# A change to a kernel

A Trainium2 kernel in raw Bass. Each change is traced through the code before it is run; then its result is given, and at the end why.

## The inputs

From the reference program:

~~~python
D_MODEL = 1024
BATCH = 1
SEQ = 512
DEPTH = 1
MEM_LEN = 256
EPS = 1e-6
SSD_INNER = 2 * D_MODEL
SSD_HEAD_DIM = 64
SSD_HEADS = SSD_INNER // SSD_HEAD_DIM
SSD_GROUPS = 4
SSD_HPG = SSD_HEADS // SSD_GROUPS
SSD_STATE = 128
SSD_CONV = 5
SSD_CHUNK = 128
SSD_XBC = SSD_INNER + 2 * SSD_GROUPS * SSD_STATE
ATTN_HEAD_DIM = 64
ATTN_Q_HEADS = D_MODEL // ATTN_HEAD_DIM
ATTN_KV_HEADS = 4
ATTN_GQA = ATTN_Q_HEADS // ATTN_KV_HEADS
ATTN_WIDTH = ATTN_Q_HEADS * ATTN_HEAD_DIM
ATTN_KV_WIDTH = ATTN_KV_HEADS * ATTN_HEAD_DIM
ATTN_WINDOW = 128
ATTN_BLOCK = 128
ROPE_THETA = 10000.0
XATTN_HEADS = 4
XATTN_HEAD_DIM = D_MODEL // XATTN_HEADS
FFN_HIDDEN = ((8 * D_MODEL + 3 * 256 - 1) // (3 * 256)) * 256
IN_SPLITS = (SSD_INNER, SSD_XBC, SSD_HEADS, SSD_HEADS, ATTN_WIDTH, ATTN_KV_WIDTH, ATTN_KV_WIDTH, 2 * D_MODEL)
IN_WIDTH = SSD_INNER + SSD_XBC + 2 * SSD_HEADS + ATTN_WIDTH + 2 * ATTN_KV_WIDTH + 2 * D_MODEL
D_MIX = D_MODEL
HGRN_W = D_MIX // 2
HGRN_HEADS = 4
def setup_inputs(seed=0):
    out = dict(first_inputs(seed))
    for name, value in second_inputs(seed + 1).items():
        if name != "x":
            out[name + "_2"] = value
    return out
def setup_inputs(seed=0):
    import zlib
    import numpy as np
    out = dict(_drawn_inputs(seed))
    spreads = {}
    factors = {'ssd_norm_g': 4.028,
     'attn_sink': 8.0,
     'norm_xattn_g': 8.0,
     'norm_mem_g': 8.0,
     'norm_ffn_g': 2.973,
     'ffn1_norm_2': 5.291,
     'mix_norm_2': 2.78,
     'lb_param_2': 8.0,
     'hgrn_out_norm_2': 8.0,
     'xattn_norm_2': 8.0,
     'mem_norm_2': 8.0,
     'ffn2_norm_2': 22.592,
     'final_norm_2': 8.077}
    for name, (base, spread) in spreads.items():
        noise = np.random.default_rng([zlib.crc32(name.encode()), seed]).standard_normal(out[name].shape)
        drawn = base * np.exp(spread * noise) if base else spread * noise
        out[name] = __import__('jax').numpy.asarray(drawn.astype(out[name].dtype))
    for name, factor in factors.items():
        out[name] = (out[name] * factor).astype(out[name].dtype)
    return out
~~~

## The kernel

This version passes the check below. Parts that the changes do not touch are left out, as marked.

~~~python
from contextlib import ExitStack
import concourse.bass as bass
from concourse import mybir
F32 = mybir.dt.float32
F32R = mybir.dt.float32r
I32 = mybir.dt.int32
ACT = mybir.ActivationFunctionType
ALU = mybir.AluOpType
AX = mybir.AxisListType
P = 128
S = 512
BASE = 17408
EPS = 1e-6
# ... lines 14 to 25 left out
    def up(self, engine, name, events, by):
        if name not in self.sems:
            self.sems[name] = self.make("s_" + name)
        self.count[name] = self.count.get(name, 0) + by
        for event in events:
            self.when[event] = (self.sems[name], self.count[name])
        if by == 1:
            self.latest[engine] = (self.sems[name], self.count[name])
        return self.sems[name], by
    def at(self, *event):
        if event not in self.when:
            assert not self.full, event
            return NONE
        return self.when[event]
# ... lines 40 to 45 left out
        self.engine, self.seen = engine, {}
    def wait_ge(self, sem, n):
        if n and self.seen.get(id(sem), 0) < n:
            self.seen[id(sem)] = n
            self.engine.wait_ge(sem, n)
# ... lines 51 to 58 left out
        self.tiles, self.use, self.n = tiles, {}, 0
        self.taken, self.uses = [-1] * len(tiles), [0] * len(tiles)
    def new(self, *key, among=None):
        i = min(among or range(len(self.tiles)), key=lambda i: self.taken[i])
        self.use[key] = i, self.uses[i]
        self.taken[i] = self.n
        self.uses[i] += 1
        self.n += 1
    def __call__(self, *key):
        return self.use[key], self.tiles[self.use[key][0]]
def build(nc, io, scr):
    with ExitStack() as ctx:
        names = [0]
        def at_kb(kb, shape, dt=F32, name="t"):
            names[0] += 1
            return nc.alloc_sbuf_tensor_at(f"{name}{names[0]}", shape, dt, offset=BASE + int(round(kb * 1024)))
        T = Counts(lambda name: ctx.enter_context(nc.semaphore(name)))
        at = T.at
        bank = [ctx.enter_context(nc.psum_tensor(f"bank{i}", [P, 512], F32)) for i in range(8)]
        NR, NH = 4, 4
        raw = [at_kb(4 * i, [P, 2, 512], name="raw") for i in range(NR)]
        whi = [at_kb(16 + 4 * i, [P, 2, 512], F32R, name="whi") for i in range(NH)]
        wlo = [at_kb(32 + 4 * i, [P, 2, 512], F32R, name="wlo") for i in range(NH)]
# ... lines 82 to 88 stand in the diff
        xh = at_kb(72, [P, 8, S], F32R, name="xh")
        xl = at_kb(88, [P, 8, S], F32R, name="xl")
        R = at_kb(112, [P, S], name="R")
# ... lines 92 to 94 left out
        Rn1, Rn2, Rn3 = small[:, 8:12], small[:, 12:16], small[:, 16:20]
# ... lines 96 to 99 left out
        ident, ones, trile, trige = (cst[:, i, :] for i in range(4))
# ... lines 101 to 157 left out
        osq = at_kb(203, [P, S], name="osq")
# ... lines 159 to 161 left out
        main, side = Ring(bank[0:4]), Ring(bank[4:8])
        tmp = Ring([at_kb(104 + i * 2, [P, S], name="T") for i in range(4)])
        zb = Ring([at_kb(kb, [P, S], name="zb") for kb in (154, 156)])
        W = Ring([at_kb(182 + 2 * i, [P, S], name="W") for i in range(3)])
        def V(name, i=0, n=1):
            o = VEC[name] + i
            return vec[:, o:o + n]
        def free(ring, name, use):
            i, n = use
            return at(name, "free", (i, n - 1)) if n else NONE
# ... lines 172 to 177 left out
        def chunk(c):
            return slice(c * P, (c + 1) * P)
# ... lines 180 to 233 left out
        OPERAND = {n: (X8h, X8l) for n in ("mix", "xat", "fa", "fb", "mix2", "xat2", "fc")}
# ... lines 235 to 240 left out
        OPERAND["hfa"] = OPERAND["hfb"] = OPERAND["hfc"] = [h[:] for h in hh], [h[:] for h in hl]
        OPERAND["w2"] = [w[:] for w in wh], [w[:] for w in wl]
# ... lines 243 to 248 stand in the diff
        def step(kind, *args):
            if kind == "mark":
                pay()
            ORDER.append((kind, args))
# ... lines 253 to 255 left out
        def load_to(j):
            while loaded[0] < min(j, NS):
                step("load", loaded[0])
                loaded[0] += 1
# ... lines 260 to 320 left out
        def gemm(name, evict, last=None):
            g = G[name]
            for j, i in enumerate(g["ids"]):
                split_to(i + 3)
                if last and i == g["ids"][-1]:
                    drain(last)
# ... lines 327 to 336 left out
        def square(tag, k):
            tmp.new("sq", tag, k)
            step("square", tag, k)
# ... lines 340 to 346 stand in the diff
                    step("mark", f"R{tag}")
                    step("spread", tag)
                aged.append(second if lag == 1 else lambda: second)
            return first
        def residual(tag, base):
            def evict(m):
                k = base + m
                step("residual", tag, k)
                if tag != "fin":
# ... lines 356 to 361 stand in the diff
        step("vec")
# ... lines 363 to 370 stand in the diff
            step("x_lo", "mix", k)
            if k % 2:
                split_to(k // 2 + 1)
        step("tables")
        for j in range(3):
# ... lines 376 to 382 stand in the diff
            side.new("spread", "mix")
            step("mark", "Rmix")
            step("spread", "mix")
            step("turn_tables")
        jobs.append(lambda: [square("mix", 6), square("mix", 7)] and (lambda: first_rms))
# ... lines 388 to 414 left out
        def attention():
            for i in range(17):
                here, last = i < 16, i - 1
# ... lines 418 to 442 left out
                if k == 3:
                    side.new("pt", last, 2)
                    step("p_turn", last, 2)
                    yield
                    step("pt_out", last, 2)
                yield
                if i:
                    side.new("pv", last)
                    step("pv", last)
                if here:
# ... lines 453 to 458 stand in the diff
        step("conv_weights")
        def ev_conv(j):
# ... lines 461 to 528 left out
        def post():
# ... lines 530 to 532 left out
            def square():
# ... lines 534 to 687 left out
        def cross(tag, out):
# ... lines 689 to 708 left out
            first = start(heads((0, 1)), 2)
            gemm(f"xq{tag}1", lambda m: step("xq_out", tag, 4 + m))
            drain(first)
# ... lines 712 to 719 left out
        def ffn(tag, out):
            if tag == "fb":
# ... lines 722 to 729 stand in the diff
                        step("mark", "Rfb2")
                        step("spread", "fb2")
                        def scale():
                            tmp.new("R1")
                            side.new("spread", "fb")
                            step("mark", "Rfb")
                            step("spread", "fb")
                            step("x_scaled")
                        return scale
                    aged.append(both)
# ... lines 740 to 853 left out
        gemm("ho0", residual("xat2", 0), last=rec)
        settle()
        gemm("ho1", residual("xat2", 4))
        cross(2, "fc")
# ... lines 858 to 868 stand in the diff
        for k in range(8):
            step("out", k)
        assert ready[0] == NS and not (jobs or aged or beside or delayed or owed)
        SUMS = {tag: (acc, S) for tag in ("mix", "xat", "fa", "fb", "mix2", "xat2", "fc", "fin")}
        SUMS.update({"fb2": (R, S), "m1": (macc, 256), "m2": (macc, 256), "h": (osq, S)})
        RNS = {tag: (Rn1, 1.0 / 1024) for tag in ("xat", "fa", "fb", "xat2", "fc", "fin")}
        RNS.update({"mix": (Rn, 1.0 / 1024), "mix2": (Rn, 1.0 / 1024), "m1": (Rmn, 1.0 / 1024), "m2": (Rmn, 1.0 / 1024),
                    "h": (small[:, 20:24], 1.0 / 128)})
        RES = {"mix": (None, None, "mix"), "xat": ("bs", None, "xat"), "fa": ("heads1", None, "ffn"),
               "fb": ("fad", None, "both"), "mix2": ("fbd", 0.5, "mix_2"), "xat2": ("rec", None, "xat_2"),
               "fc": ("heads2", None, "ffn2_2"), "fin": ("fcd", 0.5, None)}
        SUM_OF = {"xat": "mo", "fa": "xo1", "fb": "fad", "mix2": "fbd", "xat2": "ho", "fc": "xo2", "fin": "fcd"}
# ... lines 881 to 887 stand in the diff
                return stg[(j // 4) % 2][:, j % 4, :]
            return BT[:, j - 16, :] if j < 20 else CT[:, j - 20, :]
        def tensor(e, w):
            def up(name, *events):
                return T.up("pe", name, events, 1)
            def mm(out, l, r, start, stop, skip=False):
                return e.matmul(out, l, r, start=start, stop=stop, skip_group_check=skip)
            def weight_tile(name, j, m):
# ... lines 896 to 901 left out
                last = i == g["ids"][-1]
# ... lines 903 to 905 left out
                for kk in range(2):
                    k = slots[i][1] + kk
                    first = j == 0 and kk == 0
# ... lines 909 to 925 left out
            def column_sums(b, sums, width):
                for c in range(width // P):
                    ins = mm(b[:, c:c + 1], sums[:, chunk(c)], ones[:, 0:1], True, True)
                return ins
            def rms(*tag):
                u, b = side("rms", *tag)
# ... lines 932 to 950 stand in the diff
                for r in (2 * pair, 2 * pair + 1):
                    h = 4 * kv + r
# ... lines 953 to 957 left out
                    mm(b[:, 0:(k1 - k0) * P], q[b0:b0 + 64, h // 2, chunk(n)], kdup[b0:b0 + 64, kv, k0 * P:k1 * P],
                       True, True).then_inc(*up("scores", ("scores", i, r)))
            def p_turn(i, j):
# ... lines 961 to 963 left out
                w.wait_ge(*at("p norm", i))
                for r in range(4):
                    ins = e.transpose(b[:, chunk(r)], p[:, r, chunk(j)], ident)
                ins.then_inc(*up("p_turn", ("p turn", i, j)))
# ... lines 968 to 985 left out
            def dt_turn():
# ... lines 987 to 990 left out
                w.wait_ge(*at("cst"))
# ... lines 992 to 1010 left out
            def state_(g, i):
# ... lines 1012 to 1016 left out
                mm(b[:], BN[:, g, chunk(c)], xw[i % 2][:], True, True).then_inc(*up("state", ("state", g, i)))
# ... lines 1018 to 1025 left out
            def difference():
                u, b = side("dT")
                w.wait_ge(*free(side, "side", u))
                w.wait_ge(*at("cst"))
# ... lines 1030 to 1059 left out
            def across_(g, c, d):
# ... lines 1061 to 1063 left out
                mm(b[:], CT[:, g, chunk(c)], (HF, HB)[d][c][:], True, True).then_inc(*up("off", ("off", g, c, d)))
# ... lines 1065 to 1072 left out
            def x_scores(tag, h, half):
# ... lines 1074 to 1081 left out
                ins.then_inc(*up("x_scores", ("x scores", tag, h, half)))
# ... lines 1083 to 1115 left out
            def ke_turn(h):
# ... lines 1117 to 1121 left out
                ins.then_inc(*up("h_tail", ("ke turn", h)))
            def h_states(h):
# ... lines 1124 to 1129 left out
                ins.then_inc(*up("h_tail", ("h states", h)))
            def h_read(h):
# ... lines 1132 to 1136 left out
                for c in range(4):
                    ins = mm(o[:, chunk(c)], vi[:, c, chunk(h)], SC[h % 2][:, c, :], True, c == 0)
                    if c:
                        ins = mm(o[:, chunk(c)], state[c][:], qb_[:, chunk(c)], False, True)
                ins.then_inc(*up("h_tail", ("h read", h)))
# ... lines 1142 to 1150 stand in the diff
                    "h_read": h_read, "h_rms": lambda h: rms("h", h), "h_spread": h_spread}
            for kind, args in ORDER:
                if kind == "mark":
                    T.mark("pe", args[0])
                elif kind in does:
                    does[kind](*args)
        def scalar(e, w):
            def up(name, *events):
                return T.up("act", name, events, 1)
            def copy(out, in_, scale=None):
# ... lines 1161 to 1168 stand in the diff
                n = sum(x[2] for x in pieces)
                w.wait_ge(*at("load", i))
                if i >= NH:
                    w.wait_ge(*at("w used", i - NH))
                copy(whi[i % NH][:, :, 0:n], raw[i % NR][:, :, 0:n]).then_inc(*up("w_hi", ("w hi", i)))
            def x_split(tag, k):
                label, scale, gain = RES[tag]
                if tag == "mix":
                    w.wait_ge(*at("vec"))
# ... lines 1178 to 1184 left out
                copy(xh[:, k, :], xT[:, k, :], g).then_inc(*up("x_hi", ("x hi", tag, k)))
            def square(tag, k):
# ... lines 1187 to 1194 left out
                elif tag == "fb2":
                    gain = V("fin", k)
                    w.wait_ge(*at("res", "fb", k))
                else:
                    w.wait_ge(*at("res", tag, k))
                e.activation(t[:, 0:wide], src, ACT.Square, scale=gain).then_inc(*up("square", ("square", tag, k)))
            def rms(*tag):
                rn, scale = RNS[tag[0]]
                w.wait_ge(*at("rms mean", *tag))
                e.activation(rn, rn, ACT.Sqrt).then_inc(*up("rms_sqrt", ("rms sqrt", *tag)))
            def two_rms():
                rms("fb")
                w.wait_ge(*at("rms2 mean"))
                e.activation(Rn2, Rn2, ACT.Sqrt).then_inc(*up("rms_sqrt", ("rms2 sqrt",)))
            def spread(tag):
                u, b = side("spread", tag)
                width = SUMS[tag][1]
# ... lines 1212 to 1217 left out
                w.wait_ge(*at("dve", f"R{tag}"))
                w.wait_ge(*at("pool", f"R{tag}"))
                w.wait_ge(*at("spread", tag))
                copy(out[:, 0:width], b[:, 0:width]).then_inc(*up("R", ("R", tag), ("side", "free", u)))
# ... lines 1222 to 1229 left out
            def v_out(m):
                u, b = main("v", m)
                w.wait_ge(*at("full", "v", m))
                w.wait_ge(*at("rn", "mix"))
# ... lines 1234 to 1251 left out
            def p_norm(i):
# ... lines 1253 to 1258 left out
                ins.then_inc(*up("p_exp", ("p norm", i)))
# ... lines 1260 to 1265 left out
            def o_out(i):
                kv, n = ITEMS[i]
                u, b = side("pv", i)
                src = b[0:64, :].rearrange("p (a b q) -> p a b q", a=2, b=2)
                w.wait_ge(*at("pv", i))
# ... lines 1271 to 1279 stand in the diff
                w.wait_ge(*at("cwh"))
                w.wait_ge(*at("conv in", j))
# ... lines 1282 to 1313 left out
            def dt():
# ... lines 1315 to 1317 left out
                e.activation(dte[:], dte[:], ACT.Exp).then_inc(*up("scan_act", ("dt exp",)))
                w.wait_ge(*at("dt eq"))
                e.activation(acu[:], dtu[:], ACT.Ln).then_inc(*up("scan_act", ("dt ln",)))
                w.wait_ge(*at("dt floor"))
                e.activation(nac[:], nac[:], ACT.Ln).then_inc(*up("scan_act", ("ln dt",)))
                e.activation(ah[:], V("alog", 0, 64), ACT.Exp).then_inc(*up("scan_act", ("a",)))
            def cum():
# ... lines 1325 to 1328 left out
                copy(acu[:], bv[:, :, 0:64]).then_inc(*up("scan_act", ("acu",)))
                copy(tot[:], bv[:, :, 64:128]).then_inc(*up("scan_act", ("tot",), ("side", "free", u)))
                w.wait_ge(*at("acu"))
                e.activation(ea[:], acu[:], ACT.Exp).then_inc(*up("scan_act", ("ea",)))
                w.wait_ge(*at("to end"))
                e.activation(wx[:], wx[:], ACT.Exp).then_inc(*up("scan_act", ("wx exp",)))
                w.wait_ge(*at("tot"))
                e.activation(eto[:], tot[:], ACT.Exp).then_inc(*up("scan_act", ("eto",)))
                for n, rows in (("cumF", slice(0, 32)), ("cumB", slice(32, 64))):
                    u, b = side(n)
                    w.wait_ge(*at(n))
                    copy(aT[rows, :], b[rows, :]).then_inc(*up("scan_act", ("aT", n), ("side", "free", u)))
                w.wait_ge(*at("aT", "cumB"))
                copy(aTs[0:64, :], aT[:]).then_inc(*up("scan_act", ("aT hi",)))
                copy(id2[0:64, :], cst[0:64, 0, 0:64]).then_inc(*up("scan_act", ("id2 half",)))
                copy(id2[64:128, :], cst[64:128, 0, 64:128]).then_inc(*up("scan_act", ("id2",)))
# ... lines 1345 to 1358 left out
            def difference():
                u, b = side("dT")
                copy(idd[0:32, :], cst[0:32, 0, 0:32]).then_inc(*up("scan_act", ("idd half",)))
                copy(idd[32:64, :], cst[32:64, 0, 32:64]).then_inc(*up("scan_act", ("idd half",)))
                copy(idd[64:128, :], cst[64:128, 0, 0:32]).then_inc(*up("scan_act", ("idd",)))
                w.wait_ge(*at("dT"))
                copy(dTs[:], b[:]).then_inc(*up("scan_act", ("dT hi",)))
# ... lines 1366 to 1464 left out
            def i_out(m):
# ... lines 1466 to 1468 left out
                w.wait_ge(*at("rn", "mix2"))
# ... lines 1470 to 1479 left out
            def ends(h):
                last = v4(bb[:, h, :])
# ... lines 1482 to 1487 left out
                e.activation(dec[:], last[:, :, 127], ACT.Exp).then_inc(*up("head_act", ("dec", h)))
# ... lines 1489 to 1494 left out
            def h_read(h):
# ... lines 1496 to 1503 left out
                e.activation(osq[:], acc[:], ACT.Square).then_inc(*up("head_act", ("h sq", h)))
            def h_gate(h):
                w.wait_ge(*at("selected", h, 6))
                w.wait_ge(*at("h read", h))
                w.wait_ge(*at("h gated", h))
                copy(wh[h][:], osq[:]).then_inc(*up("branch_hi", ("w2 hi", h)))
# ... lines 1510 to 1516 stand in the diff
                    "o_split": o_split, "dt": dt, "cum": cum, "difference": difference, "cb": cb, "state": state_, "decay": decay, "z_out": z_out,
                    "z_square": z_square, "y_mean": y_mean, "y_turn": y_turn, "bs_out": bs_out, "m_split": m_split,
# ... lines 1519 to 1521 left out
                    "h_read": h_read, "h_rms": lambda h: rms("h", h), "h_gate": h_gate, "fin_gain": fin_gain}
# ... lines 1523 to 1527 left out
        def vector(e, w):
            def up(name, *events):
                return T.up("dve", name, events, 1)
            def tt(out, a, b, op):
                return e.tensor_tensor(out, a, b, op)
            def ts(out, a, s1, s2, op0, op1=None):
                if op1 is None:
                    return e.tensor_scalar(out, a, s1, None, op0)
# ... lines 1536 to 1542 stand in the diff
                pieces, k, lo = slots[i]
                if lo != "dve":
                    return
                n = sum(x[2] for x in pieces)
                w.wait_ge(*at("w hi", i))
                tt(wlo[i % NH][:, :, 0:n], raw[i % NR][:, :, 0:n], whi[i % NH][:, :, 0:n].bitcast(F32), ALU.subtract).then_inc(
                    *up("w_lo", ("w lo", i)))
            def x_lo(tag, k):
                gain = RES[tag][2]
                g = gboth[:, k:k + 1] if gain == "both" else V(gain, k)
                w.wait_ge(*at("x hi", tag, k))
                stt(xl[:, k, :], xT[:, k, :], g, xh[:, k, :].bitcast(F32), ALU.mult, ALU.subtract).then_inc(
                    *up("x_lo", ("x lo", tag, k)))
# ... lines 1556 to 1562 stand in the diff
                tt(sums[:, 0:width], sums[:, 0:width], t[:, 0:width], ALU.add).then_inc(
                    *up("sum", ("sum", tag, k), ("tmp", "free", n)))
            def mean(*tag):
                u, b = side("rms", *tag)
                rn, scale = RNS[tag[0]]
                n = SUMS[tag[0]][1] // P
                w.wait_ge(*at("rms sum", *tag))
                ts(rn, b[:, 0:n], scale, EPS, ALU.mult, ALU.add).then_inc(
# ... lines 1571 to 1587 stand in the diff
                w.wait_ge(*at("rn", "fb"))
                w.wait_ge(*at("rms sum", "fb2"))
                stt(Rn2, b[:, 0:4], 1.0 / 1024, Rn1, ALU.mult, ALU.mult).then_inc(
                    *up("norm", ("rn2", 0), ("side", "free", u)))
                w.wait_ge(*at("rn2", 0))
                tt(Rn2, Rn2, Rn1, ALU.mult).then_inc(*up("norm", ("rn2", 1)))
                w.wait_ge(*at("rn2", 1))
                ts(Rn2, Rn2, EPS, None, ALU.add).then_inc(*up("norm", ("rms2 mean",)))
                w.wait_ge(*at("rms2 sqrt"))
# ... lines 1597 to 1604 stand in the diff
                tt(cos[:], cos[:], R[:], ALU.mult).then_inc(*up("rotated", ("cos",)))
                w.wait_ge(*at("sin in"))
                tt(sin[:], sin[:], R[:], ALU.mult).then_inc(*up("rotated", ("sin",)))
# ... lines 1608 to 1616 left out
            def score_max(i, pair):
# ... lines 1618 to 1629 left out
                for r in (2 * pair, 2 * pair + 1):
                    u, b = side("sc", i, r)
                    w.wait_ge(*at("scores", i, r))
# ... lines 1633 to 1635 left out
            def shift(i):
# ... lines 1637 to 1640 left out
                stt(s[:, 1, :], s[:, 0, :], -0.125, nsink[:, 4 * kv:4 * kv + 4], ALU.mult, ALU.min).then_inc(
                    *up("p_norm", ("p shift", i)))
                w.wait_ge(*at("p shift", i))
                tt(s[:, 2, :], V("sink", 4 * kv, 4), s[:, 1, :], ALU.add).then_inc(*up("p_norm", ("sink shift", i)))
            def p_inverse(i):
                s = st[i % 2]
                w.wait_ge(*at("p exp", i, 3))
                tt(s[:, 4, :], s[:, 3, :], s[:, 2, :], ALU.add).then_inc(*up("p_norm", ("p sum", i)))
                w.wait_ge(*at("p sum", i))
                e.reciprocal(s[:, 5, :], s[:, 4, :]).then_inc(*up("p_norm", ("p inverse", i)))
            def conv_weights():
                w.wait_ge(*at("vec"))
                ts(cwh[:], vec[:, VEC["cw"]:VEC["cw"] + 144], 0.5, None, ALU.mult).then_inc(*up("bounds", ("cwh",)))
            def conv_in(j):
# ... lines 1655 to 1657 left out
                w.wait_ge(*at("R", "mix"))
# ... lines 1659 to 1662 left out
                tt(conv_buffer(j), b[:], R[:], ALU.mult).then_inc(*up("mixer1_in", ("conv in", j), ("main", "free", u)))
# ... lines 1664 to 1674 left out
            def silu_mul(j):
# ... lines 1676 to 1678 left out
                stt(conv_buffer(j), th[:], 1.0, ac[:], ALU.add, ALU.mult).then_inc(
                    *up("silu", ("silu", j), ("tmp", "free", n), ("tmp", "free", n2)))
            def dt_turn():
                u, b = side("dt")
                w.wait_ge(*at("dt turn"))
                w.wait_ge(*at("rn", "mix"))
# ... lines 1685 to 1687 left out
            def gate(key, k):
# ... lines 1689 to 1692 left out
                w.wait_ge(*at("R", "mix"))
                tt(t[:], b[:], R[:], ALU.mult).then_inc(*up("mixer1_in", ("gate in", key, k), ("main", "free", u)))
            def gate_out(key, k):
                n, t = tmp(key, k)
                w.wait_ge(*at("gate tanh", key, k))
                ts(t[:], t[:], 0.5, 0.5, ALU.mult, ALU.add).then_inc(*up("gate_out", ("gate out", key, k)))
# ... lines 1699 to 2003 left out
            def c_out(m):
# ... lines 2005 to 2007 left out
                tt(cu[:, m, :], b[:], R[:], ALU.mult).then_inc(*up("mixer2_in", ("c out", m), ("main", "free", u)))
            def u_out(m):
# ... lines 2010 to 2013 left out
                tt(t[:], b[:], R[:], ALU.mult).then_inc(*up("mixer2_in", ("u out", m), ("main", "free", u)))
# ... lines 2015 to 2017 left out
            def u_conv(m):
# ... lines 2019 to 2023 left out
                ts(t[:], u, k2, None, ALU.mult).then_inc(*up("u_conv", ("u conv", m, 0)))
                w.wait_ge(*at("u conv", m, 0))
                stt(t[:, 1:S], u[:, 0:S - 1], k1, t[:, 1:S], ALU.mult, ALU.add).then_inc(*up("u_conv", ("u conv", m, 1)))
                w.wait_ge(*at("u conv", m, 1))
                stt(t[:, 2:S], u[:, 0:S - 2], k0, t[:, 2:S], ALU.mult, ALU.add).then_inc(*up("u_conv", ("u conv", m, 2)))
            def b_out(m):
# ... lines 2030 to 2033 left out
                tt(t[:], b[:], R[:], ALU.mult).then_inc(*up("mixer2_in", ("b in", m), ("main", "free", u)))
# ... lines 2035 to 2039 left out
            def diagonal(h):
# ... lines 2041 to 2043 left out
                w.wait_ge(*at("cst"))
                w.wait_ge(*at("diagonal", h))
                tt(SC[h % 2][:], v4(b[:]), ident.unsqueeze(1).to_broadcast([P, 4, P]), ALU.mult).then_inc(
# ... lines 2047 to 2075 left out
            def ends(h):
                last = v4(bb[:, h, :])
# ... lines 2078 to 2080 left out
                tt(v4(ke[:]), last[:, :, 127:128].to_broadcast([P, 4, P]), last, ALU.subtract).then_inc(
                    *up("head", ("ke in", h)))
            def h_states(h):
# ... lines 2084 to 2088 left out
                e.tensor_copy(state[1][:], b[:, 0:P]).then_inc(*up("head", ("h state", h, 1)))
                for c in (1, 2):
                    w.wait_ge(*at("h state", h, c))
                    ins = stt(state[c + 1][:], state[c][:], dec[:, c:c + 1], b[:, chunk(c)], ALU.mult, ALU.add)
                    if c == 1:
                        ins.then_inc(*up("head", ("h state", h, 2)))
                    else:
                        ins.then_inc(*up("head", ("h state", h, 3), ("side", "free", u)))
            def h_rms(h):
                u, b = side("rms", "h", h)
                rn, scale = RNS["h"]
                w.wait_ge(*at("rms sum", "h", h))
                ts(rn, b[:, 0:4], scale, EPS, ALU.mult, ALU.add).then_inc(
                    *up("head", ("rms mean", "h", h), ("side", "free", u)))
            def h_diag(h):
# ... lines 2104 to 2113 stand in the diff
                w.wait_ge(*at("h spread", h))
                stt(osq[:], acc[:], V("hn", h), b[:], ALU.mult, ALU.mult).then_inc(
                    *up("head", ("h normed", h), ("side", "free", u)))
            def h_gate(h):
                w.wait_ge(*at("w2 hi", h))
                tt(wl[h][:], osq[:], wh[h][:].bitcast(F32), ALU.subtract).then_inc(
                    *up("branch_lo", ("x lo", "w2", h), ("w2 lo", h)))
# ... lines 2121 to 2130 stand in the diff
                    "gate_out": gate_out, "o_split": o_split, "ba_out": ba_out, "dt": dt, "cum": cum, "difference": difference, "skip": skip,
                    "state": state_, "decay": decay, "decayed": decayed, "y_add": y_add, "across": across_, "z_silu": z_silu, "z_gate": z_gate,
# ... lines 2133 to 2144 left out
        def gpsimd(e, w):
            def up(name, *events):
                return T.up("pool", name, events, 1)
            def tt(out, a, b, op):
                return e.tensor_tensor(out, a, b, op)
            def weight(i):
# ... lines 2151 to 2157 left out
            def square(tag, k):
                n, t = tmp("sq", tag, k)
                sums, width = SUMS[tag]
                if k and (tag in ("m1", "m2", "mix") or k == 7):
                    return
                w.wait_ge(*at("square", tag, k))
                if k:
                    w.wait_ge(*at("sum", tag, k - 1))
                    tt(sums[:, 0:width], sums[:, 0:width], t[:, 0:width], ALU.add).then_inc(
                        *up("sum_pool", ("sum", tag, k), ("tmp", "free", n)))
                    return
                if tag == "m2":
                    w.wait_ge(*at("rms sum", "m1"))
# ... lines 2171 to 2176 left out
                e.tensor_copy(sums[:, 0:width], t[:, 0:width]).then_inc(
# ... lines 2178 to 2224 left out
            def ffn_gate(tag, j):
                n, t = tmp("gate", tag, j)
                w.wait_ge(*at("ffn silu", tag, j))
                w.wait_ge(*at("R", "fb2" if tag == "fb" else tag))
                tt(t[:], t[:], R[:], ALU.mult).then_inc(*up("ffn_gate", ("ffn gate", tag, j)))
# ... lines 2230 to 2253 left out
            def h_gate(h):
                w.wait_ge(*at("h normed", h))
                w.wait_ge(*at("h silu", "g", h))
                tt(osq[:], osq[:], sg[:, h, :], ALU.mult).then_inc(*up("head_pool", ("h gated", h)))
            def out(k):
                if k not in ON_POOL:
                    return
                w.wait_ge(*at("R", "fin"))
                w.wait_ge(*at("fin gain", k))
                tt(xT[:, k, :], xT[:, k, :], R[:], ALU.mult).then_inc(*up("out_pool", ("out", k)))
            does = {"w_lo": weight, "square": square, "weigh": weigh, "state": state_,
# ... lines 2265 to 2271 left out
        def sync(e, w):
            def up(name, *events):
                return T.up("sp", "d_" + name, events, 16)
            def vectors():
                e.dma_start(vec[:], io["vecs"]).then_inc(*up("vec", ("vec",)))
            def load(i):
# ... lines 2278 to 2282 left out
                for src, c0, n in pieces:
                    there = [("load", i)] if (src, c0, n) == pieces[-1] else []
                    e.dma_start(raw[i % NR][:, :, o:o + n], src[k * P:(k + 2) * P, c0:c0 + n].rearrange(
# ... lines 2286 to 2291 stand in the diff
                e.dma_start(amask[:], io["amask"]).then_inc(*up("amask", ("amask in",)))
            def tables():
                e.dma_start(cos[:], io["cos"]).then_inc(*up("cos", ("cos in",)))
                e.dma_start(sin[:], io["sin"]).then_inc(*up("sin", ("sin in",)))
# ... lines 2296 to 2326 left out
            def x_again():
                w.wait_ge(*at("y turn", 15))
                for k in range(8):
                    e.dma_start(xT[:, k, :], io["xT"][chunk(k), :]).then_inc(*up(f"x{k}", ("x again", k)))
# ... lines 2331 to 2363 left out
            def bounds():
                for other in ENGINES:
                    w.wait_ge(*at(other, "mixer2"))
                e.dma_start(lvl[:], io["lvl"].rearrange("p (a b) -> p a b", a=7)).then_inc(*up("lvl", ("lvl in",)))
            def out(k):
                w.wait_ge(*at("out", k))
                e.dma_start(io["out"][chunk(k), :], xT[:, k, :]).then_inc(*up(f"x{k}", ("out there", k)))
            does = {"vec": vectors, "load": load, "x_in": x_in, "constants": constants, "tables": tables,
# ... lines 2372 to 2413 left out
def constants():
    import numpy as np
    i = np.arange(P)
    ident = (i[:, None] == i[None, :])
    le = i[:, None] <= i[None, :]
    cst = np.concatenate([ident, np.ones((P, P)), le, le.T], axis=1).astype(np.float32)
# ... lines 2420 to 2437 left out
def kernel(**inputs):
# ... lines 2439 to 2461 left out
    io = {k: nc.dram_tensor("in_" + k, v.shape, F32, kind="ExternalInput").ap() for k, v in arrays.items()}
    io["out"] = nc.dram_tensor("out_0", (1024, S), F32, kind="ExternalOutput").ap()
# ... lines 2464 to 2469 left out
~~~

## The check

Each version is built for the chip and then run in the instruction-level simulator with its race detector on. The run must end, and the outputs must be finite and agree with the reference within bounds. A version can fail by a data race, a semaphore race, a deadlock, NaN or inf, wrong values, a read of memory that it has not written, or a refusal by the build. The simulator fills memory that was never written with NaN and refuses most reads of bytes that still belong to an earlier tile.

## Change 1, to the kernel above

~~~diff
--- before.py
+++ after.py
@@ -82,7 +82,6 @@
         vec = at_kb(48, [P, NVEC], name="vec")
         cst = at_kb(50, [P, 4, P], name="cst")
         amask = at_kb(52, [P, 384], name="amask")
-        identr = at_kb(53.5, [P, P], F32R, name="identr")
         Rm = at_kb(54, [P, 256], name="Rm")
         dtr = at_kb(55, [P, 4, 64], name="dtr")
         xT = at_kb(56, [P, 8, S], name="xT")
@@ -243,6 +242,7 @@
         def turn_of(i):
             return (i + 2) % 10
         ORDER = []
+        ON_POOL = (0, 3)
         loaded, ready = [0], [0]
         clock, pace = [0.0], [0.5]
         jobs, aged, beside, late, delayed, tails, owed = [], [], [], [], [], [], []
@@ -340,7 +340,6 @@
         def norm(tag, lag=1, among=None):
             def first():
                 side.new("rms", tag, among=among)
-                tmp.new("diag", tag)
                 step("rms", tag)
                 def second():
                     side.new("spread", tag, among=among)
@@ -356,6 +355,8 @@
                     step("x_split", tag, k)
                     soon(1, "x_lo", tag, k)
                 square(tag, k)
+                if tag == "fin" and k in ON_POOL:
+                    step("fin_gain", k)
                 if tag == "fb":
                     square("fb2", k)
             return evict
@@ -363,8 +364,8 @@
         load_to(1)
         for k in range(8):
             step("x_in", k)
-            if k % 2:
-                load_to(1 + k // 2)
+            if k in (1, 3, 5):
+                load_to(2 + k // 2)
         step("constants")
         for k in range(8):
             step("x_split", "mix", k)
@@ -376,7 +377,6 @@
             jobs.append(lambda j=j: [square("mix", 2 * j), square("mix", 2 * j + 1)])
         def first_rms():
             side.new("rms", "mix")
-            tmp.new("diag", "mix")
             step("rms", "mix")
             return first_spread
         def first_spread():
@@ -453,6 +453,7 @@
                     step("p_inverse", i)
                 yield
             step("o_out", 15)
+        step("sinks")
         step("mark", "qkv")
         pace[0], clock[0] = 1.0, 0.75
         att = start(attention(), 3.0)
@@ -722,8 +723,6 @@
                 def first():
                     side.new("rms", "fb")
                     side.new("rms", "fb2")
-                    tmp.new("diag", "fb2")
-                    tmp.new("diag", "fb")
                     step("two_rms")
                     def both():
                         side.new("spread", "fb2")
@@ -858,11 +857,11 @@
         ffn("fc", "fin")
         pay()
         settle()
-        for k in (0, 3, 6):
-            step("fin_gain", k)
         side.new("rms", "fin")
-        tmp.new("diag", "fin")
-        step("rms", "fin")
+        side.new("last", "fin")
+        step("rms_last")
+        side.new("spread", "last")
+        step("spread_last")
         side.new("spread", "fin")
         step("mark", "Rfin")
         step("spread", "fin")
@@ -881,7 +880,6 @@
         BEFORE = {"xat": "x again", "fa": "xat", "fb": "fa", "mix2": "fb", "xat2": "mix2", "fc": "xat2", "fin": "fc"}
         SILU = {"q": (hq_, 0.5 * 128 ** -0.5), "g": (sg, 0.5)}
         LEVEL = (64, 32, 16, 8, 4, 2, 1)
-        ON_POOL = (0, 3, 6)
         ENGINES = ("pe", "act", "dve", "pool")
         def conv_buffer(j):
             if j < 16:
@@ -932,19 +930,36 @@
                 sums, width = SUMS[tag[0]]
                 w.wait_ge(*at("cst"))
                 w.wait_ge(*free(side, "side", u))
-                w.wait_ge(*at("sum", *tag, 7) if tag[0] != "h" else at("h sq", tag[1]))
+                if tag[0] == "h":
+                    w.wait_ge(*at("h sq", tag[1]))
+                else:
+                    w.wait_ge(*at("sum", tag[0], 6 if tag[0] == "fin" else 7))
                 column_sums(b, sums, width).then_inc(*up("rms_sum", ("rms sum", *tag)))
+            def rms_last():
+                rms("fin")
+                n, t = tmp("sq", "fin", 7)
+                u, b = side("last", "fin")
+                w.wait_ge(*free(side, "side", u))
+                w.wait_ge(*at("square", "fin", 7))
+                column_sums(b, t, S).then_inc(*up("rms_sum", ("last sum",)))
+            def across_partitions(b, rn, width):
+                for c in range(width // P):
+                    ins = e.transpose(b[:, chunk(c)], rn[:, c:c + 1].to_broadcast([P, P]), ident)
+                return ins
             def two_rms():
                 rms("fb")
                 rms("fb2")
             def spread(tag):
                 u, b = side("spread", tag)
-                d, t = tmp("diag", tag)
-                width = SUMS[tag][1]
                 w.wait_ge(*free(side, "side", u))
-                w.wait_ge(*at("diag", tag))
-                mm(b[:, 0:width], ones, t[:, 0:width], True, True).then_inc(
-                    *up("spread", ("spread", tag), ("tmp", "free", d)))
+                w.wait_ge(*at("rn", tag))
+                across_partitions(b, Rn3 if tag == "fb2" else RNS[tag][0], SUMS[tag][1]).then_inc(
+                    *up("spread", ("spread", tag)))
+            def spread_last():
+                u, b = side("spread", "last")
+                w.wait_ge(*free(side, "side", u))
+                w.wait_ge(*at("rn", "fin"))
+                across_partitions(b, Rn1, S).then_inc(*up("spread", ("spread", "last")))
             def scores(i, pair):
                 kv, n = ITEMS[i]
                 k0, k1 = keys(i)
@@ -1142,9 +1157,9 @@
             def h_spread(h):
                 u, b = side("hsp", h)
                 w.wait_ge(*free(side, "side", u))
-                w.wait_ge(*at("h diag", h))
-                mm(b[:], ones, osq[:], True, True).then_inc(*up("h_tail", ("h spread", h)))
-            does = {"mm": weight_tile, "rms": rms, "two_rms": two_rms, "spread": spread, "scores": scores, "p_turn": p_turn,
+                w.wait_ge(*at("rn", "h", h))
+                across_partitions(b, RNS["h"][0], S).then_inc(*up("h_tail", ("h spread", h)))
+            does = {"mm": weight_tile, "rms": rms, "rms_last": rms_last, "spread_last": spread_last, "two_rms": two_rms, "spread": spread, "scores": scores, "p_turn": p_turn,
                     "pv": pv, "turn": turn, "dt_turn": dt_turn, "cum": cum, "cb": cb, "state": state_, "difference": difference, "seg": seg, "within": within_,
                     "across": across_, "y_turn": y_turn, "x_scores": x_scores, "x_turn": x_turn, "x_pv": x_pv,
                     "diagonal": diagonal, "select": select, "ke_turn": ke_turn, "h_states": h_states,
@@ -1161,8 +1176,10 @@
                 if scale is None:
                     return e.activation(out, in_, ACT.Copy)
                 return e.activation(out, in_, ACT.Copy, scale=scale)
-            def first():
-                w.wait_ge(*at("vec"))
+            def x_in(k):
+                if k in (0, 2, 4):
+                    e.dma_start(xT[:, k, :], io["xT"][chunk(k), :]).then_inc(*T.up("act", f"d_x_early{k}", [("x in", k)], 16))
+            def sinks():
                 copy(nsink[:], V("sink", 0, 16), -1.0).then_inc(*up("nsink", ("nsink",)))
             def weight(i):
                 pieces, k, lo = slots[i]
@@ -1271,9 +1288,6 @@
                 copy(q[0:64, 2 * kv:2 * kv + 2, chunk(n)], src[:, :, 0, :]).then_inc(*up("o_out", ("o half", i)))
                 copy(q[64:128, 2 * kv:2 * kv + 2, chunk(n)], src[:, :, 1, :]).then_inc(
                     *up("o_out", ("o out", i), ("side", "free", u)))
-            def identity():
-                w.wait_ge(*at("cst"))
-                copy(identr[:], ident).then_inc(*up("scan_act", ("identr",)))
             def conv_first(j):
                 n, ac = tmp("ac", j)
                 w.wait_ge(*free(tmp, "tmp", n))
@@ -1510,7 +1524,7 @@
             def fin_gain(k):
                 w.wait_ge(*at("res", "fin", k))
                 copy(xT[:, k, :], xT[:, k, :], V("fin_2", k)).then_inc(*up("fin_gain", ("fin gain", k)))
-            does = {"vec": first, "constants": identity, "w_hi": weight, "x_split": x_split, "square": square, "rms": rms,
+            does = {"x_in": x_in, "sinks": sinks, "w_hi": weight, "x_split": x_split, "square": square, "rms": rms, "rms_last": lambda: rms("fin"),
                     "two_rms": two_rms, "spread": spread, "q_out": q_out, "k_out": k_out, "v_out": v_out,
                     "rotate": rotate, "p_exp": p_exp, "p_norm": p_norm,
                     "pt_out": pt_out, "o_out": o_out, "conv_first": conv_first, "silu": silu, "turned": turned, "dt_out": dt_out, "gate_tanh": gate_tanh,
@@ -1536,7 +1550,7 @@
                 return e.tensor_scalar(out, a, s1, s2, op0, op1)
             def stt(out, a, s, b, op0, op1):
                 return e.scalar_tensor_tensor(out, a, s, b, op0, op1)
-            def first():
+            def sinks():
                 w.wait_ge(*at("vec"))
                 tt(gboth[:], V("fin", 0, 8), V("ffn1_2", 0, 8), ALU.mult).then_inc(*up("bounds", ("gboth",)))
             def weight(i):
@@ -1556,7 +1570,7 @@
             def square(tag, k):
                 n, t = tmp("sq", tag, k)
                 sums, width = SUMS[tag]
-                if k == 0 or tag in ("m1", "m2") or (k < 7 and tag != "mix"):
+                if k == 0 or tag in ("m1", "m2") or (k < 7 and tag != "mix") or tag == "fin":
                     return
                 w.wait_ge(*at("square", tag, k))
                 w.wait_ge(*at("sum", tag, k - 1))
@@ -1571,17 +1585,16 @@
                     *up("norm", ("rms mean", *tag), ("side", "free", u)))
                 w.wait_ge(*at("rms sqrt", *tag))
                 e.reciprocal(rn, rn).then_inc(*up("norm", ("rn", *tag)))
-            def diagonals(tag, rn):
-                n, t = tmp("diag", tag)
-                w.wait_ge(*free(tmp, "tmp", n))
-                w.wait_ge(*at("rn", tag))
-                w.wait_ge(*at("cst"))
-                for c in range(SUMS[tag][1] // P):
-                    ins = ts(t[:, chunk(c)], ident, rn[:, c:c + 1], None, ALU.mult)
-                ins.then_inc(*up("norm", ("diag", tag)))
-            def rms(tag):
-                mean(tag)
-                diagonals(tag, RNS[tag][0])
+            def rms_last():
+                u, b = side("rms", "fin")
+                w.wait_ge(*at("rms sum", "fin"))
+                ts(Rn2, b[:, 0:4], 1.0 / 1024, EPS, ALU.mult, ALU.add).then_inc(*up("norm", ("rn2", 3)))
+                u, b = side("last", "fin")
+                w.wait_ge(*at("rn2", 3))
+                w.wait_ge(*at("last sum"))
+                stt(Rn1, b[:, 0:4], 1.0 / 1024, Rn2, ALU.mult, ALU.add).then_inc(*up("norm", ("rms mean", "fin")))
+                w.wait_ge(*at("rms sqrt", "fin"))
+                e.reciprocal(Rn1, Rn1).then_inc(*up("norm", ("rn", "fin")))
             def two_rms():
                 mean("fb")
                 u, b = side("rms", "fb2")
@@ -1597,8 +1610,6 @@
                 e.reciprocal(Rn3, Rn2).then_inc(*up("norm", ("rn2", 2)))
                 w.wait_ge(*at("rn2", 2))
                 tt(Rn3, Rn3, Rn1, ALU.mult).then_inc(*up("norm", ("rn", "fb2")))
-                diagonals("fb2", Rn3)
-                diagonals("fb", Rn1)
             def turn_tables():
                 w.wait_ge(*at("cos in"))
                 w.wait_ge(*at("R", "mix"))
@@ -2104,10 +2115,6 @@
                 rn = RNS["h"][0]
                 w.wait_ge(*at("rms sqrt", "h", h))
                 e.reciprocal(rn, rn).then_inc(*up("head", ("rn", "h", h)))
-                w.wait_ge(*at("rn", "h", h))
-                for c in range(4):
-                    ins = ts(osq[:, chunk(c)], ident, rn[:, c:c + 1], None, ALU.mult)
-                ins.then_inc(*up("head", ("h diag", h)))
             def h_norm(h):
                 u, b = side("hsp", h)
                 w.wait_ge(*at("h o", h))
@@ -2121,10 +2128,11 @@
             def out(k):
                 if k in ON_POOL:
                     return
-                w.wait_ge(*at("R", "fin"))
+                u, b = side("spread", "last")
+                w.wait_ge(*at("spread", "last"))
                 w.wait_ge(*at("res", "fin", k))
-                stt(xT[:, k, :], xT[:, k, :], V("fin_2", k), R[:], ALU.mult, ALU.mult).then_inc(*up("out", ("out", k)))
-            does = {"vec": first, "w_lo": weight, "x_lo": x_lo, "square": square, "rms": rms, "two_rms": two_rms,
+                stt(xT[:, k, :], xT[:, k, :], V("fin_2", k), b[:], ALU.mult, ALU.mult).then_inc(*up("out", ("out", k)))
+            does = {"sinks": sinks, "w_lo": weight, "x_lo": x_lo, "square": square, "rms": mean, "rms_last": rms_last, "two_rms": two_rms,
                     "turn_tables": turn_tables, "rotated": rotated, "score_max": score_max,
                     "shift": shift, "p_inverse": p_inverse, "conv_weights": conv_weights,
                     "conv_in": conv_in, "conv": conv, "silu_mul": silu_mul, "dt_turn": dt_turn, "gate": gate,
@@ -2286,6 +2294,8 @@
                         "(a p) n -> p a n", p=P)).then_inc(*up(f"load{i % NR}", *there))
                     o += n
             def x_in(k):
+                if k in (0, 2, 4):
+                    return
                 e.dma_start(xT[:, k, :], io["xT"][chunk(k), :]).then_inc(*up(f"x{k}", ("x in", k)))
             def constants():
                 e.dma_start(cst[:], io["cst"].rearrange("p (a b) -> p a b", a=4)).then_inc(*up("cst", ("cst",)))
~~~

### Trace

1. Hunks in order.
- `identr` (512 B) goes; `ON_POOL` becomes (0, 3) and moves up.
- `norm`, `first_rms` and the fb pair lose `tmp.new("diag", …)`.
- `evict` issues `fin_gain` for k 0 and 3.
- The loads move one slot earlier.
- A `sinks` step appears before the mark "qkv".
- The tail becomes `rms_last`, `spread_last`, then `spread fin`.
- PE: `rms` waits on sum 6 for fin; new `rms_last`; spreads become fp32 transposes of a broadcast `rn` column; `h_spread` does likewise.
- ACT: DMA of x 0, 2, 4 on `d_x_early{k}`; `sinks`; the `identity` step goes.
- DVE: the fin square is dropped; `diagonals` is replaced by direct use of `rn`; `rms_last` is new; `h diag` goes; `out` reads PSUM.
- SP skips x 0, 2, 4.

2. Loads. Before: load_to(1) at k=1, 2 at k=3, 3 at k=5, 4 at k=7. Now load_to(1) first, then 2, 3, 4 at k=1, 3, 5. Four loads in four `raw` slots either way, so no slot is reused early.

3. X by two queues. ACT issues k=0, 2, 4 and SP issues k=1, 3, 5, 6, 7, so every row block is written once. The event `("x in", k)` keeps its name; its semaphore is `d_x_early{k}` at 16. `x again` for k=0 is now the first increment on `d_x0` (16) and `out there` is the second. `when` stores the count per event, so waits follow. No two in-flight DMAs share one of these semaphores. `T.up` with by=16 leaves `latest["act"]` alone, so marks are unaffected. A DMA issued from ACT is HWDGE, legal for a plain copy.

4. Lost waits on `vec`. ACT `first` waited on it. Does ACT read `vec` earlier now? `x_split` for mix has `w.wait_ge(*at("vec"))` and precedes `sinks` in ORDER. DVE `x_lo` waits on `x hi`, which ACT produces after that wait. DVE `sinks` has its own wait. All ordered.

5. Lost waits on `cst`. ACT `identity` and DVE `diagonals` waited on it. ACT reads `cst` in `cum` (`copy(id2[0:64, :], cst…)`) after waiting on PE's cum results; PE waited on `cst` in its first `rms`. ACT `difference` comes later on the same queue. DVE passes `rms sum` mix, which also follows PE's wait. The order is carried transitively.

6. `nsink` and `gboth` are written later. Is either read first? The `sinks` step stands before `start(attention(), 3.0)`, and `shift` runs within attention. `gboth` serves fb, later still. The waits of `shift` on `nsink` are in left-out lines; the program order at least puts the writer first, and the event `("nsink",)` is kept.

7. Transpose arithmetic. `e.transpose(b[:, chunk(c)], rn[:, c:c+1].to_broadcast([P, P]), ident)`: in[k,m] = rn[k,c], so out[m,n] = in[n,m] = rn[n,c] for every m. The old form was ones.T @ diag(rn), the same matrix. Four chunks for S=512, two for width 256. Input, identity and bank are all fp32. Per the Trainium skill's PSUM page, transposes of distinct chunks in one bank are safe because nothing accumulates. The broadcast has step 0 in the free dimension and dim 0 steps one row, which is a legal partition pattern. The skill states no ban on step 0 for PE.

8. `rn` is now read by PE instead of DVE. Can the next norm overwrite it? For xat then fa: the next `mean` writes Rn1 after `rms sum fa`, which PE issues after `spread xat`. The TensorE page says matmuls start and complete in program order, so the count covers the read. For fb: fb2 reads Rn3 after `("rn","fb2")`, fb reads Rn1 after `("rn","fb")`; both precede the mix2 sums. m1 and m2 share Rmn; the placement of their steps is left out.

9. Heads. `osq` holds the squares, PE sums them, DVE computes `rn h`, PE transposes it, and `h_norm` writes `osq` after `h spread`. PE's column sums came earlier on that queue, so the overwrite is ordered. Dropping the diagonal removes one writer of `osq`. Columns 20:24 are rewritten only after the next head's `rms sum`, whose squares need the same single `osq`.

10. Freed slots. Every `diag` slot goes from both `new` and its users, so the tmp use numbers stay consistent. The fin square 7 slot is never freed now; does anything wait for it? No `tmp.new` follows it: the tail takes none. No missing event is asked for.

11. Final sums. Pool copies k=0 and adds k=1..6; DVE returns for fin. `rms` waits on `("sum","fin",6)`. `rms_last` then sums tile `t` after `("square","fin",7)`. Together that is all eight blocks. DVE: Rn2 = s/1024 + EPS; Rn1 = last/1024 + Rn2, after `("rn2", 3)` and `("last sum",)`. EPS is added once. ACT waits on `rms mean fin`, takes the square root of Rn1, and DVE inverts it. Events 0, 1, 2 of `rn2` were taken; 3 is new.

12. Side banks at the tail. Four `new` calls: rms fin, last fin, spread last, spread fin. The least recently taken is chosen each time, so four different banks. Each waits for its predecessor's release through `free`. The missing releases of rms fin and last fin are never awaited. DVE reads the spread-last bank while ACT reads the spread-fin bank: no collision.

13. `out`. DVE takes k=1, 2, 4, 5, 6, 7 with operands xT (SBUF), a scalar in SBUF and `b` (PSUM): one PSUM tensor input, legal. It waits on `spread last`, hence on `rn fin`, `last sum` and square 7, so every ACT square of xT is finished. Pool takes 0 and 3 with R from SBUF after `fin gain`.

14. Early `fin_gain`. It scales xT block k in place on ACT right after the square of that block. The square read the unscaled values, and fin has no `x_split`. Block 6 no longer has the gain applied early and DVE multiplies by `V("fin_2", k)`, so no block gets the gain twice or none.

15. R for fin. ACT writes it after the dve and pool marks; `out` on DVE does not read R. Pool waits on `("R","fin")`. The mark remains before `spread fin`.

16. Nothing traced fails. The riskiest new access is PE's read of `rn` in `across_partitions`, closed before it by `w.wait_ge(*at("rn", tag))` and after it by the next norm's wait on `rms sum`. What remains open is the left-out m1/m2 placement and the builder's view of a step-0 transpose input. A pass is expected.

Verdict before the run: it passes the check (chance of passing: 84 in 100).

### Result

The version passed the check. It also gave the right result on a Trainium2 chip.

## Why change 1 passed

A near version failed with a data race:

~~~text
PsumBankConflict: PSUM bank conflict (core 0): DVE READ(bank7) and the earlier Activation READ(bank7) both use PSUM bank 7, partitions 0-31, and nothing orders them: the earlier instruction is Activation instruction #1480 and engine DVE is only synchronized with Activation instructions through #1479.
Prior Instruction I-5191 : ACT Activation wait:S[s_spread]>=11 out=[dt.float32@R21_69_set:[[512, 128], [1, 512]]] in=[dt.float32@bank7_set:[[512, 128], [1, 512]], 0, 1, 0] func=ActivationFunctionType.Copy  update:S[s_R]++1
[cut]
~~~

From that version to this one:

~~~diff
--- before.py
+++ after.py
@@ -861,4 +861,6 @@
         side.new("last", "fin")
         step("rms_last")
+        side.new("spread", "last")
+        step("spread_last")
         side.new("spread", "fin")
         step("mark", "Rfin")
@@ -954,4 +956,9 @@
                 across_partitions(b, Rn3 if tag == "fb2" else RNS[tag][0], SUMS[tag][1]).then_inc(
                     *up("spread", ("spread", tag)))
+            def spread_last():
+                u, b = side("spread", "last")
+                w.wait_ge(*free(side, "side", u))
+                w.wait_ge(*at("rn", "fin"))
+                across_partitions(b, Rn1, S).then_inc(*up("spread", ("spread", "last")))
             def scores(i, pair):
                 kv, n = ITEMS[i]
@@ -1153,5 +1160,5 @@
                 w.wait_ge(*at("rn", "h", h))
                 across_partitions(b, RNS["h"][0], S).then_inc(*up("h_tail", ("h spread", h)))
-            does = {"mm": weight_tile, "rms": rms, "rms_last": rms_last, "two_rms": two_rms, "spread": spread, "scores": scores, "p_turn": p_turn,
+            does = {"mm": weight_tile, "rms": rms, "rms_last": rms_last, "spread_last": spread_last, "two_rms": two_rms, "spread": spread, "scores": scores, "p_turn": p_turn,
                     "pv": pv, "turn": turn, "dt_turn": dt_turn, "cum": cum, "cb": cb, "state": state_, "difference": difference, "seg": seg, "within": within_,
                     "across": across_, "y_turn": y_turn, "x_scores": x_scores, "x_turn": x_turn, "x_pv": x_pv,
@@ -2122,6 +2129,6 @@
                 if k in ON_POOL:
                     return
-                u, b = side("spread", "fin")
-                w.wait_ge(*at("spread", "fin"))
+                u, b = side("spread", "last")
+                w.wait_ge(*at("spread", "last"))
                 w.wait_ge(*at("res", "fin", k))
                 stt(xT[:, k, :], xT[:, k, :], V("fin_2", k), b[:], ALU.mult, ALU.mult).then_inc(*up("out", ("out", k)))
~~~

The easiest place to break is the tail, where the scale for `fin` is read by two engines. ACT's `spread` copies its bank to R, `copy(out[:, 0:width], b[:, 0:width])`, for Pool. DVE's `out` reads PSUM directly through `b[:]`.

The near version gave both the same bank: `out` took `side("spread", "fin")` and waited on `at("spread", "fin")`. That orders DVE after PE but not after the ACT copy. The message shows that copy, I-5191, waiting on `S[s_spread]>=11` and reading bank7, with DVE synchronized only through Activation #1479, one short of #1480. The DVE side is likely the first `stt` of `out`, k=1.

This version makes a second transposed copy of Rn1. `side.new("spread", "last")` and `side.new("spread", "fin")` follow one another, and the ring picks the least recently taken of four banks, so the banks differ. `out` waits on `at("spread", "last")`.

The deciding rule is in both message and PSUM page: two engines may not touch one bank and quadrant at once, two reads included. The page measured ScalarE read against VectorE read raising the error on 20 of 20 executes. The near version on a chip: not run.

The trace in hindsight. Step 12 decided it: four `new` calls give four banks, so the ACT and DVE reads at the tail cannot meet. Step 13 adds the right wait. Step 8's remark that the fb reads precede the mix2 sums does not bear on Rn1, since `RNS` gives mix2 `Rn`; the next Rn1 writer is xat2, after PE's later sums. Steps 6, 8 and 10 rest partly on left-out lines: the `nsink` wait, the m1 and m2 placement, and that no `tmp.new` follows square 7. The result settles the step-0 transpose input: it was built and gave right values in the simulator and on the chip. It showed no fault from the m1 and m2 placement.

To carry over. When a consumer is changed to read a PSUM bank directly instead of its SBUF copy, check whether the copying engine still reads that bank. A wait on the PE write does not order the two readers.
